# A change to a kernel

A Trainium2 kernel in raw Bass. Each change is traced through the code before it is run; then its result is given, and at the end why.

## The inputs

From the reference program:

~~~python
D_MODEL = 1024
BATCH = 1
SEQ = 512
DEPTH = 2
DEC_BATCH = 8
DEC_SEQ = 16
PAST_LEN = 1024
CHUNK = 64
N_MIXERS = 2
N_ATTN = (DEPTH + 1) // 2
N_GMLP = DEPTH // 2
N_HEADS = 8
HEAD_DIM = D_MODEL // N_HEADS
N_KV_HEADS = 2
ROPE_FRAC_DIV = 4
ROPE_THETA = 500000.0
N_IDX_HEADS = 8
IDX_DIM = 64
TOPK_MAX = 256
Q_BLOCK = 128
O_Q = N_HEADS * HEAD_DIM
O_K = O_Q + N_KV_HEADS * HEAD_DIM
O_V = O_K + N_KV_HEADS * HEAD_DIM
O_QI = O_V + N_IDX_HEADS * IDX_DIM
O_KI = O_QI + IDX_DIM
ATTN_PROJ = O_KI + N_IDX_HEADS
D_GM = D_MODEL
GM_GROUPS = 8
GM_CHUNK = 128
D_FF = 2816
CONV_W = 3
PLE_DIM = 256
EPS = 1e-6
NEG_INF = -1e30
kernel_name = 'hybrid_dsa_gmlp_streaming_step'
_drawn_inputs = setup_inputs
def setup_inputs(seed: int = 0) -> dict:
    key = jax.random.key(seed)
    ks = jax.random.split(key, 32)
    f32 = jnp.float32
    def nrm(k, shape, scale):
        return jax.random.normal(k, shape, f32) * scale
    def gain(k, shape):
        return 1.0 + 0.05 * jax.random.normal(k, shape, f32)
    return {
        'x_prompt': nrm(ks[0], (BATCH, SEQ, D_MODEL), 1.0),
        'x_sample': nrm(ks[1], (DEC_BATCH, DEC_SEQ, D_MODEL), 1.0),
        'cache_k': nrm(ks[2], (N_ATTN, DEC_BATCH, PAST_LEN, N_KV_HEADS, HEAD_DIM), 1.0),
        'cache_v': nrm(ks[3], (N_ATTN, DEC_BATCH, PAST_LEN, N_KV_HEADS, HEAD_DIM), 1.0),
        'cache_kidx': nrm(ks[4], (N_ATTN, DEC_BATCH, PAST_LEN, IDX_DIM), 1.0),
        'state_ffn_conv': nrm(ks[5], (DEPTH, DEC_BATCH, CONV_W - 1, 2 * D_FF), 1.0),
        'p_prompt': nrm(ks[6], (DEPTH, BATCH, SEQ, PLE_DIM), 1.0),
        'p_sample': nrm(ks[7], (DEPTH, DEC_BATCH, DEC_SEQ, PLE_DIM), 1.0),
        'norm_mix': gain(ks[8], (DEPTH, D_MODEL)),
        'attn_w_in': nrm(ks[9], (N_ATTN, D_MODEL, ATTN_PROJ), D_MODEL ** -0.5),
        'attn_q_norm': gain(ks[10], (N_ATTN, HEAD_DIM)),
        'attn_k_norm': gain(ks[11], (N_ATTN, HEAD_DIM)),
        'attn_w_out': nrm(ks[12], (N_ATTN, N_HEADS * HEAD_DIM, D_MODEL), (N_HEADS * HEAD_DIM) ** -0.5),
        'gmlp_w_in': nrm(ks[13], (N_GMLP, D_MODEL, 2 * D_GM), D_MODEL ** -0.5),
        'gmlp_v_norm': gain(ks[14], (N_GMLP, D_GM)),
        'gmlp_w_spatial': nrm(ks[15], (N_GMLP, GM_GROUPS, GM_CHUNK, GM_CHUNK), GM_CHUNK ** -0.5),
        'gmlp_b_spatial': gain(ks[16], (N_GMLP, GM_GROUPS, GM_CHUNK)),
        'gmlp_w_out': nrm(ks[17], (N_GMLP, D_GM, D_MODEL), D_GM ** -0.5),
        'norm_ffn': gain(ks[18], (DEPTH, D_MODEL)),
        'ffn_w_up': nrm(ks[19], (DEPTH, D_MODEL, 2 * D_FF), D_MODEL ** -0.5),
        'ffn_conv_w': nrm(ks[20], (DEPTH, CONV_W, 2 * D_FF), CONV_W ** -0.5),
        'ffn_conv_b': nrm(ks[21], (DEPTH, 2 * D_FF), 0.01),
        'ffn_w_down': nrm(ks[22], (DEPTH, D_FF, D_MODEL), D_FF ** -0.5),
        'norm_ple': gain(ks[23], (DEPTH, D_MODEL)),
        'ple_w_gate': nrm(ks[24], (DEPTH, D_MODEL, D_MODEL), D_MODEL ** -0.5),
        'ple_w_proj': nrm(ks[25], (DEPTH, PLE_DIM, D_MODEL), PLE_DIM ** -0.5),
    }
def setup_inputs(seed=0):
    import zlib
    import numpy as np
    out = dict(_drawn_inputs(seed))
    spreads = {}
    factors = {'attn_q_norm': 6.177, 'ffn_conv_b': 6.374, 'norm_ple': 5.291, 'gmlp_b_spatial': 2.678}
    for name, (base, spread) in spreads.items():
        noise = np.random.default_rng([zlib.crc32(name.encode()), seed]).standard_normal(out[name].shape)
        drawn = base * np.exp(spread * noise) if base else spread * noise
        out[name] = __import__('jax').numpy.asarray(drawn.astype(out[name].dtype))
    for name, factor in factors.items():
        out[name] = (out[name] * factor).astype(out[name].dtype)
    return out
~~~

## The kernel

This version passes the check below. Parts that the changes do not touch are left out, as marked.

~~~python
from contextlib import ExitStack
import concourse.bass as bass
from concourse import mybir
F32, F32R, BF16 = mybir.dt.float32, mybir.dt.float32r, mybir.dt.bfloat16
ACT = mybir.ActivationFunctionType
ALU = mybir.AluOpType
AX = mybir.AxisListType.X
P = 128
D = 1024
KC = D // P
TP, NB, TQ = 512, 8, 16
TS = NB * TQ
T = TP + TS
TT = T // P
PAST = 1024
KEYS = PAST + TQ
H, G, R = 8, 2, 4
# ... lines 18 to 22 left out
PC = 2
WU = 256
CONV_ROOM = 7424
EPS = 1e-6
SCALE = float(P) ** -0.5
NEG = -1e30
TAKEN = -3e38
# ... lines 30 to 38 stand in the diff
def counts(keys):
    return {k: n + 1 for n, k in enumerate(keys)}
def phases():
    out = [("qkv", [KC] * 9), ("attn_out", [KC] * 4)]
    for l in range(2):
        if l:
            out += [("gmlp_v", [KC] * 4), ("gmlp_u", [KC] * 4), ("gmlp_out", [KC] * 4)]
        for q, n in enumerate(PARTS):
# ... lines 47 to 49 left out
PH = phases()
UNITS = [(name, i, k) for name, ks in PH for i, k in enumerate(ks)]
# ... lines 52 to 54 left out
QI, KI, Q, KU, V = (0, 2), 1, 3, 7, 8
ZSTART = [ZQI, ZKI, ZQI + WU, ZQ, ZQ + WU, ZQ + 2 * WU, ZQ + 3 * WU, ZK, ZV]
INDEX_AFTER = 2
WKI = ZEND - ZKI
# ... lines 59 to 64 left out
def bass_hybrid_step(nc, weights, xT_in, pT_in, gains_in, qkgain_in, rope_in, ident_in, onehot_in, qeq_in,
                     keyT_in, val_in, kidxT_in, pastT_in, convw_in, vgain_in, spat_in, spat_s_in, sbias_in,
                     yT_out, k_out, v_out, ki_out, gv_out, conv_out):
    with ExitStack() as ctx:
        def sb(name, shape, dt=F32, stack=ctx):
            return stack.enter_context(nc.sbuf_tensor(name, shape, dt))
        def sem(name):
            return ctx.enter_context(nc.semaphore(name))
        with ExitStack() as ix:
# ... lines 74 to 76 left out
            bias_s = sb("bias_s", [P, KEYS], BF16, ix)
# ... lines 78 to 96 left out
        ident = sb("ident", [P, P])
        ident_b = sb("ident_b", [P, P], BF16)
        ones = sb("ones", [P, P])
        eps = sb("eps", [P, 1])
# ... lines 101 to 105 left out
        warm = sb("warm", [P, 1])
        at = ExitStack()
        qT = sb("qT", [P, H, T], F32, at)
        kT = sb("kT", [P, G, T], F32, at)
        vtok = sb("vtok", [P, TT, G * P], F32, at)
        qiT = sb("qiT", [P, HI // 2, TP], F32, at)
        q_smp = sb("q_smp", [P, NB, H * TQ], F32, at)
        qi_two = sb("qi_two", [P, NB // 2, P], F32, at)
        kiT = sb("kiT", [P, T], F32, at)
# ... lines 115 to 120 stand in the diff
        z = [sb(f"z{i}", [P, TT, WU], F32, pj) for i in range(2)]
        zs = sb("zs", [P, TT, WU], F32, pj)
        z_ki = sb("z_ki", [P, T], F32, pj)
        head_sq = z_ki[:, 0:P]
        rope = sb("rope", [P, TT, 48], F32, pj)
        qkgain = sb("qkgain", [P, 2, P], F32, pj)
        hstat = sb("hstat", [P, 3, TT * 2], F32, pj)
        rope_q = sb("rope_q", [P, 4, TT, 16], F32, pj)
        q_scale = sb("q_scale", [P, 1], F32, pj)
# ... lines 130 to 134 left out
        key_b = [sb(f"key_b{i}", [P, G, KEYS], F32, ad) for i in range(KV)]
        val_b = [sb(f"val_b{i}", [P, 9, G * P], F32, ad) for i in range(KV)]
        bias_p = [bias_p0] + [sb(f"bias_p{j}", [P, (j + 1) * P], BF16, ad) for j in range(1, 4)]
        onehot = sb("onehot", [P, NB * P], BF16, ad)
        probs = [sb(f"probs{i}", [P, KEYS], F32, ad) for i in range(2)]
# ... lines 140 to 154 left out
        a_hi = sb("a_hi", [P, KC, T], F32R)
        a_lo = sb("a_lo", [P, KC, T], F32R)
# ... lines 157 to 186 left out
        psum = ctx.enter_context(nc.psum_tensor("psum", [P, 8, 512], F32))
        flat = psum[:, :, :].rearrange("p b c -> p (b c)")
        NU = len(UNITS)
        FIRST = {name: BASE[name] for name, _ in PH}
# ... lines 191 to 204 left out
        product, n_product = sem("product"), counts([(u, j) for u in range(NU) for j in range(products_of[u])])
# ... lines 206 to 208 left out
        op_hi, n_op_hi = sem("op_hi"), counts(op_keys)
# ... lines 210 to 229 left out
        head_rms, n_head_rms = sem("head_rms"), counts(range(Q, V))
        head_inv, n_head_inv = sem("head_inv"), counts(range(Q, V))
        head_normed, n_head_normed = sem("head_normed"), counts(range(Q, V))
        z_done, n_z_done = sem("z_done"), counts(range(V))
        turned, n_turned = sem("turned"), counts([(i, e) for i in range(V) for e in range(1 if i == KI else 2)])
        turned_out, n_turned_out = sem("turned_out"), counts(list(n_turned))
        s_kout = sem("s_kout")
        s_vout = sem("s_vout")
# ... lines 238 to 253 left out
        w_rows_ready, n_w_rows_ready = sem("w_rows_ready"), counts([0])
        w_rows_turned, n_w_rows_turned = sem("w_rows_turned"), counts([0])
        w_sel_ready, n_w_sel_ready = sem("w_sel_ready"), counts([0])
        sel_done, n_sel_done = sem("sel_done"), counts(range(NB // 2))
# ... lines 258 to 267 stand in the diff
        exp_done, n_exp_done = sem("exp_done"), counts(range(NA))
        sum_inverse, n_sum_inverse = sem("sum_inverse"), counts(range(NA))
        pt_ready, n_pt_ready = sem("pt_ready"), counts(range(NA))
        pt_taken, n_pt_taken = sem("pt_taken"), counts(range(NA))
        out_ready, n_out_ready = sem("out_ready"), counts(range(NA))
        out_taken, n_out_taken = sem("out_taken"), counts(range(NA))
        o_scaled, n_o_scaled = sem("o_scaled"), counts(range(NA))
        o_turned, n_o_turned = sem("o_turned"), counts(range(NA))
        s_key = [sem(f"s_key{i}") for i in range(KV)]
        s_val = [sem(f"s_val{i}") for i in range(KV)]
        key_new, n_key_new = sem("key_new"), counts(range(NB))
# ... lines 279 to 309 left out
        def bank2(j, w):
            return psum[:, 2 * j:2 * j + 2, 0:w]
# ... lines 312 to 315 left out
        def f32(ap):
            return ap.bitcast(F32)
        def padded(ap, n):
# ... lines 319 to 324 stand in the diff
            eng.wait_ge(s_kout, 32)
        def lower_part(eng, u):
            if u in by_pool:
                eng.wait_ge(w_lo_pool, n_w_lo_pool[u])
            else:
                eng.wait_ge(w_lo_ready, n_w_lo_ready[u])
        @block.sync
        def _(sp):
# ... lines 333 to 347 left out
            sp.dma_start(ident[:, :], ident_in).then_inc(s_const, 16)
# ... lines 349 to 356 left out
            def load_kidx(m):
                for r in range(2):
                    rows = slice(DI * r, DI * r + DI)
                    sp.dma_start(kidx_b[m % 2][rows, 0:PAST], kidxT_in[m + 4 * r][rows]).then_inc(s_kidx[m % 2], 16)
# ... lines 361 to 363 left out
                load_unit(u)
            for m in range(2, NB // 2):
                sp.wait_ge(idx_s_ready, n_idx_s_ready[m - 2, 2, 1])
# ... lines 367 to 383 stand in the diff
            for l in range(2):
                if l:
                    sp.wait_ge(pads, n_pads[0, FC - 1])
                    sp.dma_start(pastT[:, :, :], pastT_in[:, 1]).then_inc(s_past, 16)
                first_ple = FIRST[f"ple{l}"]
                for u in range(done, first_ple):
# ... lines 390 to 393 left out
                    name, i, _ = UNITS[u - 1]
# ... lines 395 to 412 left out
        def index_pe(pe, turn):
# ... lines 414 to 451 left out
            for m in range(NB // 2):
                for c, (k0, w) in enumerate(chunks(KEYS)):
                    samples(m, c, k0, w)
                    if m:
                        sel(m - 1, c, k0, w)
                    if c:
# ... lines 458 to 506 stand in the diff
                                            ident[:, :])
                last.then_inc(pt_ready, 1)
            def weigh(s):
                kind, a, h = att[s]
                pe.wait_ge(pt_taken, n_pt_taken[s])
                if s >= 2:
                    pe.wait_ge(out_taken, n_out_taken[s - 2])
                o = psum[:, 6 + s % 2, :]
                if kind == "p":
                    for i in range(a + 1):
                        last = pe.matmul(o[:, 0:P], probsT[s % 2][:, i, :],
                                         vtok[:, i, P * (h // R):P * (h // R) + P], start=(i == 0), stop=(i == a))
                else:
                    pe.wait_ge(s_val[a % KV], 32 * (a // KV + 1))
                    for i in range(9):
                        m = P if i < 8 else TQ
                        for g in range(G):
                            last = pe.matmul(o[64 * g:64 * g + 64, 0:P], probsT[s % 2][0:m, i, 64 * g:64 * g + 64],
                                             val_b[a % KV][0:m, i, P * g:P * g + P], start=(i == 0), stop=(i == 8))
                last.then_inc(out_ready, 1)
            def turn_rows(s):
                pe.wait_ge(o_scaled, n_o_scaled[s])
# ... lines 529 to 542 stand in the diff
                if u - 1 in by_proj:
                    pe.wait_ge(proj_ready, n_proj_ready[int(UNITS[u - 1][0][3]), KC - 2 + j])
                elif u - 1 in by_act:
# ... lines 546 to 576 stand in the diff
                wl = w_lo(u)[:, 0:KC * w].rearrange("p (k c) -> p k c", k=KC)
                if u:
                    lower_part(pe, u)
                for j, tiles in enumerate((range(4), (4,))):
                    free(u, j)
                    if u == INDEX_AFTER + 1 and j:
                        pe.wait_ge(relu_p_ready, len(n_relu_p_ready))
                    if ready and j == 0:
                        for k in range(KC):
# ... lines 586 to 593 left out
                            for t in tiles:
                                out = psum[:, t // 2, WU * (t % 2):WU * (t % 2) + w]
                                for n, (x, ww) in enumerate(((hi, wh), (hi, wl), (lo, wh))):
                                    last = pe.matmul(out, x[:, k, P * t:P * t + P], ww[:, k, :],
                                                     start=(k == 0 and n == 0 and t % 2 == 0),
                                                     stop=(k == KC - 1 and n == 2 and t % 2 == 1),
                                                     skip_group_check=True)
                        last.then_inc(product, 1)
# ... lines 602 to 609 left out
                    last.then_inc(product, 1)
                    extra(u, j)
            def product_ki(u, hi, lo):
                wh = w_hi(u)[:, 0:KC * WKI].rearrange("p (k c) -> p k c", k=KC)
                wl = w_lo(u)[:, 0:KC * WKI].rearrange("p (k c) -> p k c", k=KC)
# ... lines 615 to 621 left out
                last.then_inc(product, 1)
# ... lines 623 to 628 left out
                last.then_inc(product, 1)
                extra(u, 1)
            def product_proj(u, l):
                wh = w_hi(u)[:, 0:PC * D].rearrange("p (k c) -> p k c", k=PC)
                wl = w_lo(u)[:, 0:PC * D].rearrange("p (k c) -> p k c", k=PC)
                lower_part(pe, u)
                pe.wait_ge(p_lo_ready, n_p_lo_ready[l])
                for c in range(KC):
# ... lines 637 to 646 left out
                    last.then_inc(product, 1)
# ... lines 648 to 677 left out
            def extra(u, j):
                name, i, _ = UNITS[u]
# ... lines 680 to 684 left out
                if name == "qkv" and i == KI + 1 and j == 0:
# ... lines 686 to 688 left out
                    pe.transpose(psum[:, 7, 0:P], w_rows[:, :], ident[:, :]).then_inc(w_rows_turned, 1)
# ... lines 690 to 700 left out
            def mix(n):
# ... lines 702 to 707 left out
                for t in range(TT):
                    o = 2048 + 1024 * (n % 2) + P * t
                    last = pe.matmul(flat[:, o:o + P], v_tok[:, t, P * n:P * n + P], spat[n % 2][:, t // 4, :],
                                     start=True, stop=True)
                last.then_inc(mix_ready, 1)
            def operand(stage):
                return lambda k: pe.wait_ge(op_lo, n_op_lo[stage, k])
            for i in range(9):
                if i == KI:
                    product_ki(i, a_hi_0, a_lo_0)
                else:
# ... lines 719 to 727 stand in the diff
                        product_a(FIRST["gmlp_v"] + i, a_hi, a_lo, operand("mix1") if i == 0 else None)
                    for i in range(4):
                        product_b(FIRST["gmlp_u"] + i, a_hi, a_lo, T // 2)
                    for i in range(4):
                        product_b(FIRST["gmlp_out"] + i, g_hi, g_lo, T // 2, operand("gate") if i == 0 else None)
                for q, n in enumerate(PARTS):
                    for i in range(n):
                        product_b(FIRST[f"up{l}{q}"] + i, up_hi[l], up_lo[l], 256,
                                  operand(f"ffn{l}") if q == i == 0 else None)
# ... lines 737 to 767 left out
        def take_scores_act(act):
            act.wait_ge(score_min, n_score_min[0])
            act.activation(score_s[:, :], flat[:, 2048:2048 + KEYS], ACT.Identity, bias=found[:, 0:1]).then_inc(score_taken, 1)
        def attention_act(act, split_hi):
            after_projection(act)
            def turn_out_probs(s):
                kind, a, h = att[s]
                act.wait_ge(pt_ready, n_pt_ready[s])
                if s >= 2:
# ... lines 777 to 783 stand in the diff
                    act.activation(probsT[s % 2][0:TQ, 8, :], flat[0:TQ, 2560:2688], ACT.Copy).then_inc(pt_taken, 1)
            def take_out(s):
                kind, a, h = att[s]
                act.wait_ge(out_ready, n_out_ready[s])
                if kind == "s" and a + KV < NB:
                    b = a + KV
                    act.dma_start(val_b[b % KV][:, 0:8, :], val_in[b]).then_inc(s_val[b % KV], 16)
                    act.dma_start(val_b[b % KV][0:TQ, 8, :], vtok[TQ * b:TQ * b + TQ, TT - 1, :]).then_inc(s_val[b % KV], 16)
                o = psum[:, 6 + s % 2, 0:P]
                act.wait_ge(sum_inverse, n_sum_inverse[s])
                act.activation(o_row[s % 2][:, :], o, ACT.Copy, scale=stat[:, 3, s:s + 1]).then_inc(o_scaled, 1)
            def take_turned(s):
                kind, a, h = att[s]
                act.wait_ge(o_turned, n_o_turned[s])
                o = psum[:, 6 + s % 2, P:2 * P]
                if kind == "p":
                    act.activation(qT[:, h, P * a:P * a + P], o, ACT.Copy).then_inc(out_taken, 1)
                else:
                    act.activation(qT[:, :, TP + TQ * a:TP + TQ * a + TQ], o.rearrange("p (h q) -> p h q", q=TQ), ACT.Copy)\
                       .then_inc(out_taken, 1)
            for s in range(NA + 3):
# ... lines 805 to 817 stand in the diff
                if s >= 3:
                    take_turned(s - 3)
                if 2 <= s < NA + 2:
                    take_out(s - 2)
        def gated_mlp_act(act, split_hi, root_col, root_row, operand_hi, square_x):
            for i in range(4):
# ... lines 824 to 830 left out
                for j, tiles in enumerate((range(4), (4,))):
                    act.wait_ge(product, n_product[u, j])
# ... lines 833 to 845 left out
            act.activation(rcol[:, 6, :], rcol[:, 5, :], ACT.Sqrt, bias=eps[:, 0:1], scale=1.0 / D).then_inc(v_rms, 1)
# ... lines 847 to 860 left out
        def _(act):
# ... lines 862 to 864 left out
            def split_hi(u):
# ... lines 866 to 869 left out
                if u >= 2:
                    act.wait_ge(product, n_product[u - 2, products_of[u - 2] - 1])
                act.activation(w_hi(u)[:, 0:n], w_raw[u % 2][:, 0:n], ACT.Copy).then_inc(w_hi_ready, 1)
            def operand_hi(stage, n, dst, src, gain=None):
                act.activation(dst[:, n, :], src, ACT.Copy, scale=1.0 if gain is None else gains[:, gain, n:n + 1])\
                   .then_inc(op_hi, 1)
# ... lines 876 to 880 left out
            def root_row(norm):
                act.wait_ge(row_sum, n_row_sum[norm])
                act.activation(rms[:, :].rearrange("p (a t) -> p a t", a=2), psum[:, 6:8, 0:T // 2], ACT.Sqrt,
                               bias=eps[:, 0:1], scale=1.0 / D).then_inc(row_rms, 1)
# ... lines 885 to 888 left out
            for n in range(KC):
                act.wait_ge(x_load[n], 16)
                operand_hi("mix0", n, a_hi_0, xT[:, n, :], 0)
                if n == 0:
                    act.wait_ge(s_w0, 16)
                    act.activation(w_hi(0)[:, 0:WU * KC // 2], w_raw[0][:, 0:WU * KC // 2], ACT.Copy).then_inc(w0_hi, 1)
# ... lines 895 to 905 left out
            act.activation(ident_b[:, :], ident[:, :], ACT.Copy).then_inc(s_const, 16)
# ... lines 907 to 915 left out
            def project(i):
# ... lines 917 to 926 left out
                if i == KI:
                    act.wait_ge(product, n_product[i, 0])
                    act.activation(halves(z_ki[0:WKI, :]), psum[0:WKI, 0:2, 0:T // 2], ACT.Copy).then_inc(free_act, 1)
                    act.wait_ge(product, n_product[i, 1])
# ... lines 931 to 937 left out
                for j, tiles in enumerate((range(4), (4,))):
                    act.wait_ge(product, n_product[i, j])
# ... lines 940 to 963 left out
            def turn_out(i, e):
                if (i, e) in n_turned:
                    act.wait_ge(turned, n_turned[i, e])
                    src = flat[:, 2048 + 1024 * e:2048 + 1024 * e + T]
# ... lines 968 to 976 left out
                    elif i in QI:
                        pair = i + e
                        act.activation(qiT[:, pair, :], src[:, 0:TP], ACT.Copy)
                        for half in range(2):
                            a, c = DI * half, DI * half + TQ * pair
                            for r in range(2):
                                last = act.activation(qi_two[DI * r:DI * r + DI, :, c:c + TQ],
                                                      src[a:a + DI, TP + 64 * r:TP + 64 * r + 64]
                                                      .rearrange("p (m q) -> p m q", q=TQ), ACT.Copy)
                    else:
# ... lines 987 to 1001 stand in the diff
                    act.wait_ge(free_dve, n_free_dve[FIRST["attn_out"] + i, n % 2])
                    operand_hi("ffn0", n, g_hi, xT[:, n, :], 1)
                    square_x("ffn0", n)
            for l in range(2):
                if l:
                    gated_mlp_act(act, split_hi, root_col, root_row, operand_hi, square_x)
                for q, np_ in enumerate(PARTS):
                    for i in range(np_):
# ... lines 1010 to 1028 left out
                        if i == 0 and q:
                            act.wait_ge(product, n_product[LAST[f"down{l}{q - 1}"], 1])
                        if i == 0 and not q:
                            act.wait_ge(product, n_product[LAST["gmlp_out" if l else "attn_out"], 1])
                        act.activation(hid_hi[l][:, i, :], hidden[:, :], ACT.Copy).then_inc(h_hi, 1)
                    for i in range(4):
                        split_hi(FIRST[f"down{l}{q}"] + i + 1)
                        if q == len(PARTS) - 1:
# ... lines 1037 to 1039 left out
                            for n in (2 * i, 2 * i + 1):
                                act.wait_ge(free_dve, n_free_dve[FIRST[f"down{l}{q}"] + i, n % 2])
                                square_x(f"ple{l}", n)
                                if n == 0:
                                    act.wait_ge(product, n_product[LAST[f"up{l}{q}"], 1])
                                operand_hi(f"ple{l}", n, up_hi[l], xT[:, n, :], 2 if l == 0 else 5)
                def take_proj(n):
                    act.wait_ge(product, n_product[FIRST[f"ple{l}"], n])
# ... lines 1048 to 1082 left out
        def mask_steps(dve, link):
            last = f32(guess[:, 0:1])
            def count_above():
                dve.tensor_scalar(found_eq[:, :], score_s[:, :], last, None, ALU.is_equal)
                link(dve.tensor_scalar(bias_s[:, :], score_s[:, :], last, 0.0, ALU.is_gt, ALU.add,
                                       accum_out=found[:, 2:3]))
            def rank_equal():
                dve.tensor_tensor_scan(found_rank[:, :], found_eq[:, :], found_eq[:, :], 0.0, ALU.add, ALU.bypass)
                link(dve.tensor_scalar(found[:, 3:4], found[:, 2:3], -1.0, float(TOPK_S), ALU.mult, ALU.add))
            def take_equal():
                link(dve.scalar_tensor_tensor(out=found_eq[:, :], in0=found_rank[:, :], scalar=found[:, 3:4],
                                              in1=found_eq[:, :], op0=ALU.is_le, op1=ALU.mult))
            def hide_samples():
# ... lines 1096 to 1102 stand in the diff
            def inverse_sum(s):
                dve.wait_ge(exp_done, n_exp_done[s])
                dve.reciprocal(stat[:, 3, s:s + 1], stat[:, 2, s:s + 1]).then_inc(sum_inverse, 1)
            def row_max(s):
# ... lines 1107 to 1132 stand in the diff
                    find([3])
# ... lines 1134 to 1142 stand in the diff
            def link(ins):
                links[0] += 1
                ins.then_inc(chain, 1)
                dve.wait_ge(chain, links[0])
            def split_lo(u):
# ... lines 1148 to 1153 left out
            def operand_lo(stage, n, hi, lo, src, gain=None):
                dve.wait_ge(op_hi, n_op_hi[stage, n])
                dve.scalar_tensor_tensor(out=lo[:, n, :], in0=src, scalar=1.0 if gain is None else gains[:, gain, n:n + 1],
                                         in1=f32(hi[:, n, :]), op0=ALU.mult, op1=ALU.subtract).then_inc(op_lo, 1)
            def inverse_col(norm):
                dve.wait_ge(col_sum, n_col_sum[norm])
                dve.tensor_scalar(rcol[:, 0, :], psum[:, 5, 0:TT], 1.0 / D, EPS, ALU.mult, ALU.add).then_inc(col_ms, 1)
# ... lines 1161 to 1177 left out
            for n in range(KC):
# ... lines 1179 to 1182 left out
                if n == 0:
                    dve.wait_ge(w0_hi, 1)
                    dve.tensor_tensor(w_lo(0)[:, 0:WU * KC // 2], w_raw[0][:, 0:WU * KC // 2],
                                      f32(w_hi(0)[:, 0:WU * KC // 2]), ALU.subtract).then_inc(w0_lo, 1)
                if n == 1:
                    dve.wait_ge(w_hi_ready, n_w_hi_ready[0])
                    dve.tensor_tensor(w_lo(0)[:, WU * KC // 2:], w_raw[0][:, WU * KC // 2:],
                                      f32(w_hi(0)[:, WU * KC // 2:]), ALU.subtract).then_inc(w_lo_ready, 1)
# ... lines 1191 to 1209 left out
            def find(tiles):
                for j in tiles:
                    last = dve.max(best[:, j, :], score_p[j][:, :])
                link(last)
            def mark(tiles):
                for j in tiles:
                    last = dve.match_replace(score_p[j][:, :], best[:, j, :], score_p[j][:, :], TAKEN)
                link(last)
            def sum_heads(n):
# ... lines 1219 to 1221 left out
                src, acc, wcol = relu_p[n % 2][:, 0:w], score_p[j][:, :], wi[:, j, h:h + 1]
                if h == 0:
                    ins = dve.tensor_scalar(acc, src, wcol, None, ALU.mult)
                else:
                    dve.wait_ge(summed_heads, n_summed_heads[n - 1])
                    ins = dve.scalar_tensor_tensor(out=acc, in0=src, scalar=wcol, in1=acc, op0=ALU.mult, op1=ALU.add)
# ... lines 1228 to 1231 left out
            count_above, rank_equal, take_equal, hide_samples = mask_steps(dve, link)
            def project(i):
# ... lines 1234 to 1251 left out
                if i == V:
                    link(dve.memset(bias_p[0][:, :], 0.0))
                    dve.memset(bias_p[0][0:64, 64:P], NEG).then_inc(bias_ready, 1)
# ... lines 1255 to 1260 left out
                if Q <= i:
                    zh = zz[:, :, :].rearrange("p t (h d) -> p (t h) d", d=P)
                    dve.wait_ge(head_rms, n_head_rms[i])
                    dve.reciprocal(hstat[:, 2, :], hstat[:, 1, :]).then_inc(head_inv, 1)
# ... lines 1265 to 1270 stand in the diff
                        rotate(zz, 2, P, 16, 0).then_inc(z_done, 1)
                        return
                    if i == Q:
                        dve.wait_ge(rope_q_ready, 4)
# ... lines 1275 to 1290 left out
            def index_dve():
# ... lines 1292 to 1304 left out
                dve.wait_ge(sel_done, len(n_sel_done))
                dve.tensor_reduce(found[:, 0:1], flat[:, 2048:2048 + KEYS], AX, ALU.min, negate=True).then_inc(score_min, 1)
                link(dve.memset(guess[:, 0:1], 1 << 30))
            for i in range(9):
# ... lines 1309 to 1318 stand in the diff
                xn = halves(xT[:, n, :])
                dve.tensor_tensor(xn, bank2(j, T // 2), xn, ALU.add).then_inc(free_dve, 1)
            for i in range(4):
                split_lo(FIRST["attn_out"] + i + 1)
                for j in range(2):
                    add_product(FIRST["attn_out"] + i, j, 2 * i + j)
                for n in (2 * i, 2 * i + 1):
                    operand_lo("ffn0", n, g_hi, g_lo, xT[:, n, :], 1)
            for l in range(2):
                if l:
# ... lines 1329 to 1339 left out
                    for i in range(4):
# ... lines 1341 to 1343 left out
                        for j in range(2):
                            n = 2 * i + j
                            dve.wait_ge(product, n_product[u, j])
# ... lines 1347 to 1370 left out
                for q, np_ in enumerate(PARTS):
                    for i in range(np_):
# ... lines 1373 to 1381 left out
                        for j in range(2):
                            dve.wait_ge(product, n_product[u, j])
# ... lines 1384 to 1417 left out
                for i in range(4):
                    u = FIRST[f"ple{l}"] + 1 + i
                    split_lo(u + 1)
                    for j in range(2):
                        dve.wait_ge(product, n_product[u, j])
# ... lines 1423 to 1453 left out
        def _(pool):
            pool.memset(ones[:, :], 1.0).then_inc(s_const_pool, 1)
            pool.memset(eps[:, :], EPS).then_inc(s_const_pool, 1)
            def add_squares(norm):
                for n in range(KC):
# ... lines 1459 to 1470 left out
                    else:
                        ins = pool.tensor_tensor(square_sum[:, :], square_sum[:, :], square[:, k % 2, :], ALU.add)
# ... lines 1473 to 1488 left out
            pool.dma_start(ki_out[0:TP].rearrange("(t p) c -> p t c", p=P), z[KI % 2][:, 0:4, 0:DI]).then_inc(s_kiout, 16)
            pool.dma_start(ki_out[TP:T], z[KI % 2][:, 4, 0:DI]).then_inc(s_kiout, 16)
            pool.wait_ge(turned_out, n_turned_out[KI, 0])
            pool.wait_ge(pool_zero, n_pool_zero["w_sel"])
            for m in range(NB // 2):
                if m >= 2:
                    pool.wait_ge(idx_s_ready, n_idx_s_ready[m - 2, 2, 1])
                for r in range(2):
                    rows, c = slice(DI * r, DI * r + DI), TP + TQ * (m + 4 * r)
                    ins = pool.tensor_copy(kidx_b[m % 2][rows, PAST:KEYS], kiT[rows, c:c + TQ])
                ins.then_inc(kidx_new, 1)
            pool.wait_ge(z_done, n_z_done[KU])
            pool.dma_start(k_out[0:TP].rearrange("(t p) c -> p t c", p=P), z[KU % 2][:, 0:4, :]).then_inc(s_kout, 16)
            pool.dma_start(k_out[TP:T], z[KU % 2][:, 4, :]).then_inc(s_kout, 16)
            pool.wait_ge(free_act, n_free_act[V, 1])
            pool.dma_start(v_out[0:TP].rearrange("(t p) c -> p t c", p=P), vtok[:, 0:4, :]).then_inc(s_vout, 16)
            pool.dma_start(v_out[TP:T], vtok[:, 4, :]).then_inc(s_vout, 16)
# ... lines 1506 to 1513 stand in the diff
                    gated_mlp_pool(pool)
                    add_squares("ffn1")
                pool.wait_ge(free_dve, n_free_dve[FIRST["gmlp_out" if l else "attn_out"], 0])
# ... lines 1517 to 1542 left out
            pool.wait_ge(s_vout, 32)
            pool.wait_ge(s_kiout, 32)
def kernel(**inputs):
# ... lines 1546 to 1590 left out
    onehot = np.zeros((P, NB, P), np.float32)
# ... lines 1592 to 1644 left out
~~~

## The check

Each version is built for the chip and then run in the instruction-level simulator with its race detector on. The run must end, and the outputs must be finite and agree with the reference within bounds. A version can fail by a data race, a semaphore race, a deadlock, NaN or inf, wrong values, a read of memory that it has not written, or a refusal by the build. The simulator fills memory that was never written with NaN and refuses most reads of bytes that still belong to an earlier tile. The race detector takes semaphore waits and drains, with what follows from them, as order. Queue order serves between TensorE's matmuls and transposes, except in the row-tile case below; on another engine it does not order a compute instruction's write after an earlier compute instruction's read, whatever the distance. It also counts as data races, when nothing orders them, two engines on one PSUM bank and 32-partition quadrant, reads included; two matmuls from different row tiles of one tiling mode into one bank and quadrant; and two Pool instructions in which different Q7 cores both read or both write the same 16 partitions, the cores being counted from each operand's start partition. A wait on an engine's compute instruction covers its earlier compute instructions. Most reads of SBUF or PSUM bytes last written under another tensor's name are refused, padding included.

## Change 1, to the kernel above

~~~diff
--- before.py
+++ after.py
@@ -30,9 +30,10 @@
 TOPK_P, TOPK_S = 128, 256
 KV = 3
 BITS = {3: (7, 2), 4: (4, 2), 5: (4, 2), 6: (4, 2), 7: (4, 0)}
-PAIR_ROUNDS = (2, 2, 3, 2, 2, 3, 2, 0)
-LONG_ROUNDS = (1, 3, 4, 7)
-LONG_ROUNDS_P = (1, 2, 4, 5, 7, 8, 9, 10, 11, 12, 13, 14)
+PAIR_ROUNDS = (1, 1, 2) + (1,) * 12 + (0,)
+LONG_ROUNDS = (3, 7, 11, 15)
+LONG_ROUNDS_P = (1, 2, 4, 5, 7, 8, 9, 10, 12, 13, 14)
+OPENED = ((0, 1), (2, 3), (4,), ())
 ZQ, ZK, ZV, ZQI, ZKI, ZW, ZEND = 0, 1024, 1280, 1536, 2048, 2112, 2120
 PADW = 2 + TP + NB * (2 + TQ) + 16
 CW = TP + NB * (2 + TQ)
@@ -115,6 +116,7 @@
         wi = sb("wi", [P, TT, HI], F32, at)
         pj = ExitStack()
         w_hi_0 = [sb(f"w_hi_0{i}", [P, KC * WU], F32R, pj) for i in range(2)]
+        sb("key_room", [P, 2 * (G * KEYS - KC * WU)], F32, pj)
         w_lo_0 = [sb(f"w_lo_0{i}", [P, KC * WU], F32R, pj) for i in range(2)]
         a_hi_0 = sb("a_hi_0", [P, KC, T], F32R, pj)
         a_lo_0 = sb("a_lo_0", [P, KC, T], F32R, pj)
@@ -258,10 +260,11 @@
         counted, n_counted = sem("counted"), counts(range(30, -1, -1))
         score_min, n_score_min = sem("score_min"), counts([0])
         score_taken, n_score_taken = sem("score_taken"), counts([0])
-        att = [("p", 0, h) for h in range(H)] + [("s", b, 0) for b in range(NB)]
+        att = [item for i in range(NB) for item in (("p", 0, i), ("s", i, 0))]
         att += [("p", j, h) for j in range(1, 4) for h in range(H)]
         NA = len(att)
-        S0, S1 = H, H + NB
+        S1 = 2 * NB
+        smp = [2 * b + 1 for b in range(NB)]
         bias_ready, n_bias_ready = sem("bias_ready"), counts(["p0", "s", "p1", "p2", "p3"])
         logits, n_logits = sem("logits"), counts(range(NA))
         neg_max, n_neg_max = sem("neg_max"), counts(range(NA))
@@ -319,6 +322,24 @@
             return ap[:, TP:TP + n * (TQ + 2)].rearrange("p (i e) -> p i e", e=TQ + 2)[:, :, 0:2]
         def chunks(width, size=512):
             return [(c, min(size, width - c)) for c in range(0, width, size)]
+        def key_of(b):
+            return (b + 1) % KV
+        def beside(s):
+            return s <= S1 and att[s][0] == "p"
+        def last_user(s):
+            if beside(s):
+                return s - 2 if s == S1 else s - 4
+            return max(s - 3, S1 if (s - S1) % 3 == 2 else S1 - 1)
+        def score_bank(s):
+            if beside(s):
+                o = P + P * (s // 2 % 2) if s < S1 else P
+                return psum[:, 2, o:o + P * (att[s][1] + 1)]
+            return psum[:, (s - S1) % 3, 0:P * (att[s][1] + 1)]
+        def turned_bank(s):
+            if beside(s):
+                o = P + P * (s // 2 % 2) if s < S1 else P
+                return psum[:, 5, o:o + P * (att[s][1] + 1)]
+            return psum[:, 3 + (s - S1) % 3, 0:P * (att[s][1] + 1)]
         def after_projection(eng):
             eng.wait_ge(free_act, n_free_act[LAST["qkv"], 1])
             eng.wait_ge(turned_out, len(n_turned_out))
@@ -367,17 +388,20 @@
                 load_kidx(m)
             for u in range(INDEX_AFTER + 4, FIRST["attn_out"] + 2):
                 load_unit(u)
+            sp.wait_ge(product, n_product[KU, 1])
+            sp.dma_start(key_b[key_of(0)][:, :, 0:PAST], keyT_in[0]).then_inc(s_key[key_of(0)], 16)
             after_projection(sp)
             for b in range(NB):
                 if b >= KV:
-                    sp.wait_ge(logits, n_logits[S0 + b - KV])
-                sp.dma_start(key_b[b % KV][:, :, 0:PAST], keyT_in[b]).then_inc(s_key[b % KV], 16)
+                    sp.wait_ge(logits, n_logits[smp[b - KV]])
                 if b == 0:
                     sp.dma_start(onehot[:, :], onehot_in).then_inc(s_onehot, 16)
+                else:
+                    sp.dma_start(key_b[key_of(b)][:, :, 0:PAST], keyT_in[b]).then_inc(s_key[key_of(b)], 16)
                 if b < KV:
                     sp.dma_start(val_b[b][:, 0:8, :], val_in[b]).then_inc(s_val[b], 16)
                     sp.dma_start(val_b[b][0:TQ, 8, :], vtok[TQ * b:TQ * b + TQ, TT - 1, :]).then_inc(s_val[b], 16)
-            sp.wait_ge(logits, n_logits[S1 - 1])
+            sp.wait_ge(logits, n_logits[smp[NB - 1]])
             for n0 in (0, KC // 2):
                 sp.dma_start(xT[:, n0:n0 + KC // 2, :], xT_in[:, n0:n0 + KC // 2, :]).then_inc(s_xr, 16)
             done = FIRST["attn_out"] + 2
@@ -458,49 +482,48 @@
                         head_pair(PAIRS_AHEAD + 2 * m + c - 1)
             for c, (k0, w) in enumerate(chunks(KEYS)):
                 sel(NB // 2 - 1, c, k0, w)
-        def attention_pe(pe):
+        def attention_pe(pe, open_output):
             pe.wait_ge(free_act, n_free_act[LAST["qkv"], 1])
             pe.wait_ge(turned_out, len(n_turned_out))
             def scores(s):
                 kind, a, h = att[s]
                 if kind == "p":
-                    if S1 <= s < S1 + 3:
-                        pe.wait_ge(exp_done, n_exp_done[S1 - 1])
-                    elif s >= 3:
-                        pe.wait_ge(exp_done, n_exp_done[s - 3])
+                    if s >= 4:
+                        pe.wait_ge(exp_done, n_exp_done[last_user(s)])
                     if h == 0:
                         pe.wait_ge(bias_ready, n_bias_ready[f"p{a}"])
-                    w = P * (a + 1)
-                    pe.matmul(psum[:, s % 3, 0:w], ident_b[:, :], bias_p[a][:, :], start=True, stop=False)
-                    pe.matmul(psum[:, s % 3, 0:w], qT[:, h, P * a:P * a + P], kT[:, h // R, 0:w],
+                    out = score_bank(s)
+                    pe.matmul(out, ident_b[:, :], bias_p[a][:, :], start=True, stop=False)
+                    pe.matmul(out, qT[:, h, P * a:P * a + P], kT[:, h // R, 0:P * (a + 1)],
                               start=False, stop=True).then_inc(logits, 1)
                     return
-                pe.wait_ge(exp_done, n_exp_done[s - 1])
-                if a == 0:
+                if a:
+                    pe.wait_ge(exp_done, n_exp_done[s - 2])
+                else:
                     pe.wait_ge(bias_ready, n_bias_ready["s"])
                     pe.wait_ge(s_onehot, 16)
-                pe.wait_ge(s_key[a % KV], 16 * (a // KV + 1))
+                pe.wait_ge(s_key[key_of(a)], 16 * (a // KV + 1))
                 pe.wait_ge(key_new, n_key_new[a])
                 for c, (k0, w) in enumerate(chunks(KEYS)):
                     pe.matmul(psum[:, c, 0:w], onehot[:, P * a:P * a + P], bias_s[:, k0:k0 + w],
                               start=True, stop=False, skip_group_check=True)
+                for c, (k0, w) in enumerate(chunks(KEYS)):
                     for g in range(G):
                         last = pe.matmul(psum[64 * g:64 * g + 64, c, 0:w],
                                          q_smp[:, a, 64 * g:64 * g + 64],
-                                         key_b[a % KV][:, g, k0:k0 + w], start=False, stop=True, skip_group_check=True)
+                                         key_b[key_of(a)][:, g, k0:k0 + w], start=False, stop=True, skip_group_check=True)
                 last.then_inc(logits, 1)
             def turn_probs(s):
                 kind, a, h = att[s]
                 pe.wait_ge(exp_done, n_exp_done[s])
                 if kind == "p":
-                    if S1 <= s < S1 + 3:
-                        pe.wait_ge(pt_taken, n_pt_taken[S1 - 1])
-                    elif s >= 3:
-                        pe.wait_ge(pt_taken, n_pt_taken[s - 3])
+                    if s >= 4:
+                        pe.wait_ge(pt_taken, n_pt_taken[last_user(s)])
                     for i in range(a + 1):
-                        last = pe.transpose(psum[:, 3 + s % 3, P * i:P * i + P], probs[s % 2][:, P * i:P * i + P], ident[:, :])
+                        last = pe.transpose(turned_bank(s)[:, P * i:P * i + P], probs[s % 2][:, P * i:P * i + P], ident[:, :])
                 else:
-                    pe.wait_ge(pt_taken, n_pt_taken[s - 1])
+                    if a:
+                        pe.wait_ge(pt_taken, n_pt_taken[s - 2])
                     for i in range(9):
                         m = P if i < 8 else TQ
                         last = pe.transpose(flat[0:m, 1536 + P * i:1536 + P * i + P], probs[s % 2][:, P * i:P * i + m],
@@ -529,14 +552,18 @@
                 pe.transpose(psum[:, 6 + s % 2, P:2 * P], o_row[s % 2][:, :], ident[:, :]).then_inc(o_turned, 1)
             scores(0)
             for s in range(NA + 3):
+                if s < S1 and att[s][0] == "s" and s >= 2:
+                    weigh(s - 2)
                 if 1 <= s <= NA:
                     turn_probs(s - 1)
-                if 2 <= s < NA + 2:
-                    weigh(s - 2)
                 if s >= 3:
                     turn_rows(s - 3)
+                if 2 <= s < NA + 2 and not (s < S1 and att[s][0] == "s"):
+                    weigh(s - 2)
                 if s + 1 < NA:
                     scores(s + 1)
+                if s >= NA - 1:
+                    open_output(OPENED[s - NA + 1])
         @block.tensor
         def _(pe):
             def free(u, j):
@@ -546,31 +573,39 @@
                     pe.wait_ge(free_act, n_free_act[u - 1, j])
                 elif u >= 1:
                     pe.wait_ge(free_dve, n_free_dve[u - 1, j])
-            def product_b(u, hi, lo, split, ready=None):
+            def part_b(u, hi, lo, split, j, ks, ready=None):
                 K = UNITS[u][2]
                 wh = w_hi(u)[:, 0:K * WU].rearrange("p (k c) -> p k c", k=K)
                 wl = w_lo(u)[:, 0:K * WU].rearrange("p (k c) -> p k c", k=K)
+                for k in ks:
+                    if ready and j == 0:
+                        ready(k)
+                    for n, (w, x) in enumerate(((wh, hi), (wh, lo), (wl, hi))):
+                        for bank, t0, t1 in ((0, 0, split), (1, split, T)):
+                            last = pe.matmul(psum[:, 2 * j + bank, 0:t1 - t0], w[:, k, P * j:P * j + P],
+                                             x[:, k, t0:t1], start=(k == 0 and n == 0),
+                                             stop=(k == K - 1 and n == 2))
+                return last
+            def product_b(u, hi, lo, split, ready=None, opened=0):
+                K = UNITS[u][2]
                 lower_part(pe, u)
-                def part(j, ks):
-                    for k in ks:
-                        if ready and j == 0:
-                            ready(k)
-                        for n, (w, x) in enumerate(((wh, hi), (wh, lo), (wl, hi))):
-                            for bank, t0, t1 in ((0, 0, split), (1, split, T)):
-                                last = pe.matmul(psum[:, 2 * j + bank, 0:t1 - t0], w[:, k, P * j:P * j + P],
-                                                 x[:, k, t0:t1], start=(k == 0 and n == 0),
-                                                 stop=(k == K - 1 and n == 2))
-                    return last
                 kept = {"down": 1, "gmlp": 2}.get(UNITS[u][0][:4], 0) if ready else 0
                 if kept:
                     for j in range(2):
                         free(u, j)
-                        part(j, range(K - kept))
+                        part_b(u, hi, lo, split, j, range(K - kept), ready)
                 for j in range(2):
                     if not kept:
                         free(u, j)
-                    part(j, range(K - kept, K) if kept else range(K)).then_inc(product, 1)
+                    ks = range(K - kept, K) if kept else range(opened if j == 0 else 0, K)
+                    part_b(u, hi, lo, split, j, ks, ready).then_inc(product, 1)
                     extra(u, j)
+            def open_output(ks):
+                u = FIRST["attn_out"]
+                lower_part(pe, u)
+                free(u, 0)
+                if ks:
+                    part_b(u, a_hi, a_lo, T // 2, 0, ks, operand("attn"))
             def product_a(u, hi, lo, ready=None):
                 w = WIDTH[u]
                 wh = w_hi(u)[:, 0:KC * w].rearrange("p (k c) -> p k c", k=KC)
@@ -719,9 +754,10 @@
                     product_a(i, a_hi_0, a_lo_0, operand("mix0") if i == 0 else None)
                 if i == INDEX_AFTER:
                     index_pe(pe, turn)
-            attention_pe(pe)
+            attention_pe(pe, open_output)
             for i in range(4):
-                product_b(FIRST["attn_out"] + i, a_hi, a_lo, T // 2, operand("attn") if i == 0 else None)
+                product_b(FIRST["attn_out"] + i, a_hi, a_lo, T // 2, operand("attn") if i == 0 else None,
+                          opened=sum(map(len, OPENED)) if i == 0 else 0)
             for l in range(2):
                 if l:
                     for i in range(4):
@@ -777,7 +813,7 @@
                     act.wait_ge(out_ready, n_out_ready[s - 2])
                 if kind == "p":
                     w = a + 1
-                    src = psum[:, 3 + s % 3, 0:P * w].rearrange("p (i r) -> p i r", r=P)
+                    src = turned_bank(s).rearrange("p (i r) -> p i r", r=P)
                     act.activation(probsT[s % 2][:, 0:w, :], src, ACT.Copy).then_inc(pt_taken, 1)
                 else:
                     act.activation(probsT[s % 2][:, 0:8, :], flat[:, 1536:2560].rearrange("p (i r) -> p i r", r=P), ACT.Copy)
@@ -805,13 +841,13 @@
                 if s < NA:
                     kind, a, h = att[s]
                     w = P * (a + 1) if kind == "p" else KEYS
-                    src = psum[:, s % 3, 0:w] if kind == "p" else flat[:, 0:w]
+                    src = score_bank(s) if kind == "p" else flat[:, 0:w]
                     act.wait_ge(neg_max, n_neg_max[s])
                     if s >= 2:
                         act.wait_ge(pt_ready, n_pt_ready[s - 2])
                     act.activation(probs[s % 2][:, 0:w], src, ACT.Exp, bias=stat[:, 1, s:s + 1],
                                    accum_out=stat[:, 2, s:s + 1]).then_inc(exp_done, 1)
-                if s == NA - 3:
+                if s == S1 - 3:
                     split_hi(FIRST["attn_out"])
                 if 1 <= s <= NA:
                     turn_out_probs(s - 1)
@@ -987,15 +1023,12 @@
                         last = act.activation(kiT[:, :], src, ACT.Copy)
                     last.then_inc(turned_out, 1)
             for i in range(9):
+                if i == V:
+                    act.activation(warm[:, :], eps[:, :], ACT.Exp)
                 project(i)
                 if i == INDEX_AFTER:
                     index_act(act, turn_out, lambda: take_scores_act(act))
-            act.activation(warm[:, :], eps[:, :], ACT.Exp)
             attention_act(act, split_hi)
-            act.wait_ge(out_taken, len(n_out_taken))
-            act.wait_ge(s_vout, 32)
-            for n in range(KC):
-                operand_hi("attn", n, a_hi, qT[:, n, :])
             for i in range(4):
                 split_hi(FIRST["attn_out"] + i + 1)
                 for n in (2 * i, 2 * i + 1):
@@ -1096,7 +1129,7 @@
                 link(dve.tensor_tensor(found_eq[:, :], found_eq[:, :], bias_s[:, :], ALU.add))
                 dve.tensor_scalar(bias_s[:, :], found_eq[:, :], 0.5, NEG, ALU.is_lt, ALU.mult).then_inc(bias_ready, 1)
             return count_above, rank_equal, take_equal, hide_samples
-        def attention_dve(dve, link, split_lo, find, mark, hide_samples):
+        def attention_dve(dve, link, split_lo, operand_lo, find, mark, hide_samples):
             def hide(j):
                 link(dve.tensor_scalar(bias_p[j][:, :], score_p[j][:, :], TAKEN / 2, NEG, ALU.is_gt, ALU.mult))
                 dve.memset(bias_p[j][0:64, P * j + 64:P * j + P], NEG).then_inc(bias_ready, 1)
@@ -1107,26 +1140,27 @@
                 if s:
                     inverse_sum(s - 1)
                 kind, a, h = att[s]
-                src = psum[:, s % 3, 0:P * (a + 1)] if kind == "p" else flat[:, 0:KEYS]
+                src = score_bank(s) if kind == "p" else flat[:, 0:KEYS]
                 dve.wait_ge(logits, n_logits[s])
                 dve.tensor_reduce(stat[:, 1, s:s + 1], src, AX, ALU.max, negate=True).then_inc(neg_max, 1)
-            row_max(0)
-            row_max(1)
+            def operand_attn(h):
+                dve.wait_ge(out_taken, n_out_taken[NA - H + h])
+                dve.tensor_copy(a_hi[:, h, :], qT[:, h, :]).then_inc(op_hi, 1)
+                operand_lo("attn", h, a_hi, a_lo, qT[:, h, :])
             hide_samples()
-            for s in range(2, S0):
+            for s in range(S1):
                 row_max(s)
-            after_projection(dve)
-            for b in range(NB):
-                row_max(S0 + b)
-                for _ in range(PAIR_ROUNDS[b]):
+                for _ in range(PAIR_ROUNDS[s]):
                     find([1, 2])
                     mark([1, 2])
-                if b == NB - 2:
+                if s == S1 - 2:
+                    after_projection(dve)
                     hide(1)
                     hide(2)
-                if b in LONG_ROUNDS:
+                if s in LONG_ROUNDS:
                     find([3])
                     mark([3])
+            dve.wait_ge(s_vout, 32)
             for s in range(S1, NA):
                 row_max(s)
                 if s - S1 in LONG_ROUNDS_P:
@@ -1134,9 +1168,12 @@
                     mark([3])
                 if s == S1 + 2 * H - 1:
                     hide(3)
-                if s == NA - 3:
                     split_lo(FIRST["attn_out"])
+                if s >= NA - 4:
+                    operand_attn(s - NA + 4)
             inverse_sum(NA - 1)
+            for h in range(4, H):
+                operand_attn(h)
         @block.vector
         def _(dve):
             links = [0]
@@ -1265,6 +1302,8 @@
                     search(dve, link, range(left - 1, left - 1 - late, -1))
                     if i == KU:
                         count_above()
+                        find([3])
+                        mark([3])
                     dve.wait_ge(head_normed, n_head_normed[i])
                     if i == KU:
                         link(dve.tensor_tensor(zh, zh, qkgain[:, 1, :].unsqueeze(1).broadcast_to([P, 2 * TT, P]), ALU.mult))
@@ -1309,10 +1348,7 @@
                 project(i)
                 if i == INDEX_AFTER:
                     index_dve()
-            attention_dve(dve, link, split_lo, find, mark, hide_samples)
-            dve.wait_ge(s_vout, 32)
-            for n in range(KC):
-                operand_lo("attn", n, a_hi, a_lo, qT[:, n, :])
+            attention_dve(dve, link, split_lo, operand_lo, find, mark, hide_samples)
             dve.wait_ge(s_xr, 32)
             def add_product(u, j, n):
                 dve.wait_ge(product, n_product[u, j])
@@ -1506,8 +1542,8 @@
             after_projection(pool)
             for b in range(NB):
                 if b >= KV:
-                    pool.wait_ge(logits, n_logits[S0 + b - KV])
-                pool.tensor_copy(key_b[b % KV][:, :, PAST:KEYS], kT[:, :, TP + TQ * b:TP + TQ * b + TQ]).then_inc(key_new, 1)
+                    pool.wait_ge(logits, n_logits[smp[b - KV]])
+                pool.tensor_copy(key_b[key_of(b)][:, :, PAST:KEYS], kT[:, :, TP + TQ * b:TP + TQ * b + TQ]).then_inc(key_new, 1)
             add_squares("ffn0")
             for l in range(2):
                 if l:
~~~

### Trace

1. The hunks, in order.
   - Constants: `PAIR_ROUNDS` becomes 16 long, the long rounds are re-dealt, and `OPENED` is new.
   - `key_room`: 64 floats inside the `pj` stack.
   - `att`: prompt tile 0 heads and samples interleaved; `S1`, `smp`.
   - `key_of`: new key slots; `beside`, `last_user`, `score_bank`, `turned_bank`: new PSUM places for prompt items.
   - Sync: `key_b[key_of(0)]` loads early, after `product[KU, 1]`.
   - PE: waits of `scores` and `turn_probs`, step order, `open_output`, `part_b`.
   - ACT: sources renamed, `split_hi(attn_out)` earlier, the `warm` Exp moved, the attn operand loop and its waits on `out_taken` and `s_vout` removed.
   - DVE: one loop over `S1`, an extra find and mark of tile 3 at `KU`, `operand_attn`.
   - Pool: `smp` and `key_of` in the `key_b` tail copy.

2. Round counts. `PAIR_ROUNDS` sums to 1+1+2+12+0 = 16, and the old tuple also sums to 16. Tile 3 gets 1 at `KU`, 4 from `LONG_ROUNDS` and 11 from `LONG_ROUNDS_P`, 16 against the old 4+12. The last long round is at offset 14, and `hide(3)` comes at offset 15. These agree.

3. `key_room`. `G * KEYS` = 2080 and `KC * WU` = 2048, so the pad is 64 floats. With both stacks at one base, `w_hi_0[0]` holds floats 0 to 2048, `w_hi_0[1]` 2048 to 4096, and the pad 4096 to 4160. `key_b[1]` holds 2080 to 4160. `key_of(0)` = 1, so the early load lands on `w_hi_0[1]` and the pad only. The wait on product 7 (`KU`) retires that buffer if units alternate by parity; the definition of `w_hi` and the opening of `ad` are left out. Nothing printed contradicts it.

4. Key slots. `key_of(b)` = 1, 2, 0, 1, ... and sample b reuses the slot of b-3 after `logits[smp[b - KV]]`. `s_key` reaches 16·(a//3+1). For b = 3 this is slot 1 at 32. Sound.

5. Score banks. Is any bank shared by a prompt item and a sample?
   - Sample: `psum[:, c, 0:w]` over `chunks(1040)` gives bank 0 (512), bank 1 (512) and bank 2 columns 0 to 16.
   - Prompt item beside it: `psum[:, 2, o:...]` with o = 128 or 256, bank 2 again.
   - Columns are disjoint, but all 128 partitions and the bank are the same. By the Trainium skill (PSUM page), two engines in one bank and quadrant at once collide even at disjoint columns, reads included. Each PE write to bank 2 must therefore be ordered against the DVE and ACT reads of the other item.

6. First trips by hand. `att` = p0h0, s0, p0h1, s1, ...
   - PE calls `scores(0)`: bank 2, columns 128 to 256, `logits` = 1.
   - PE step s=0: `turn_probs`, `turn_rows` and `weigh` are all skipped by their conditions. Then `scores(1)`, sample a = 0, takes the else branch: `bias_ready["s"]` (2), `s_onehot`, `s_key[1]` 16, `key_new` 1. It then writes banks 0, 1 and 2.
   - DVE: `hide_samples()`, which raises `bias_ready` to 2, then `row_max(0)`, which waits `logits` ≥ 1 and reads bank 2 columns 128 to 256 through `score_bank(0)`.
   - ACT: exp(0) reads the same columns after `neg_max[0]`.
   - Question: does anything put these reads before the chunk-2 write of `scores(1)`? `bias_ready["s"]` precedes `row_max(0)` on DVE. `s_onehot` and `s_key` come from loads, and `key_new` from Pool. None follows `neg_max[0]` or `exp_done[0]`. The old line `pe.wait_ge(exp_done, n_exp_done[s - 1])` supplied that order, and now `exp_done[s - 2]` stands only under `if a:`. So the write and both reads are unordered.

7. Second trip, to see whether the first is an edge case.
   - PE step 1: `turn_probs(0)` waits `exp_done` ≥ 1, then `scores(2)`: `s >= 4` is false and h = 1, so there is no wait. It writes bank 2 columns 256 to 384.
   - DVE `row_max(1)` reads `flat[:, 0:KEYS]`, which includes bank 2 columns 0 to 16, once `logits` ≥ 2; ACT exp(1) reads the same.
   - Nothing makes PE wait for `neg_max[1]` or `exp_done[1]`.

8. Middle and last trips.
   - PE step 7: `weigh(5)`, `turn_probs(6)` waits `exp_done[6]`, then `scores(8)` waits `exp_done[last_user(8)]` = `exp_done[4]`. Sample 7's `row_max` and exp read bank 2 meanwhile. Open again.
   - s = 16 = S1: `last_user` is 14, columns 128 to 384, while sample 15 is being read. Open.
   - Between DVE and ACT the bank is guarded: `row_max(s)` starts with `inverse_sum(s - 1)`, which waits `exp_done[s - 1]`. Only the PE side lacks the order.

9. Turned banks. Sample transposes cover flat 1536 to 2688, so bank 5 columns 0 to 128 on partitions 0 to 15; prompt items use bank 5 from column 128.
   - Odd steps: `weigh(s - 2)` comes first and waits `pt_taken` of the sample, so the prompt transpose follows that copy.
   - Even steps, for example step 2: `turn_probs(1)` waits `exp_done[1]` only. ACT runs exp(1) before `turn_out_probs(0)`, so ACT's read of bank 5 for item 0 may still run. `weigh(0)`, which waits `pt_taken[0]`, comes after. This is unordered too, in quadrant 0.

10. `operand_attn` and the waits.
   - `op_hi` is now raised by DVE for "attn". ACT raises "ffn0" only after `free_dve` of `attn_out`, which follows those, so the counts stay ordered.
   - DVE after `row_max(NA-4)` waits `out_taken[NA-8]`. ACT reaches that at its step NA-5, needing only `row_max(NA-5)`. No cycle.
   - `a_hi` is written while the last items run; its place relative to the `ad` buffers is left out.
   - The removed ACT wait on `s_vout` is now held by DVE before its `S1` loop, and later ACT stages follow DVE increments.
   - `open_output` uses banks 0 and 1 from step NA-1. `operand("attn")` waits `op_lo` for k = 0 onwards, not `exp_done[NA-1]`. NA = 40: item 39 uses bank (39-16)%3 = 2, item 38 bank 1, item 37 bank 0; `turn_probs(38)` has waited `exp_done[38]`. Closed.

11. Step order on PE. `weigh(s)` needs `out_taken[s - 2]`, whose `turn_rows` was issued a step earlier, and ACT reaches it without a later PE step. No deadlock is seen.

12. Weighing. The earliest fault is step 6: from the very first sample, PE writes bank 2 while DVE and ACT may read it, and the pattern recurs for all eight pairs. Bank 5 adds a second instance. Values may come out right in simulation because the columns are disjoint, but the check counts unordered accesses of two engines to one bank and quadrant as a data race. The forecast is a PSUM bank conflict.

Verdict before the run: it fails with a data race (chance of passing: 6 in 100).

### Result

The version failed with a data race.

~~~text
PsumBankConflict: PSUM bank conflict (core 0): PE WRITE(psum) and the earlier Activation READ(psum) both use PSUM bank 2, partitions 0-31, and nothing orders them: the earlier instruction is Activation instruction #259 and engine PE is only synchronized with Activation instructions through #258.
Prior Instruction I-12378 : ACT Activation wait:S[neg_max]>=1 out=[dt.float32@probs0_set:[[1040, 128], [1, 128]], dt.float32@stat_set+80:[[160, 128], [1, 1]]] in=[dt.float32@psum_set+1152:[[4096, 128], [1, 128]], dt.float32@stat_set+40:[[160, 128], [1, 1]], 1, 0] func=ActivationFunctionType.Exp  update:S[exp_done]++1
Current Instruction I-1691 :  PE Matmult out=[dt.float32@psum_set+1024:[[4096, 128], [1, 16]]] in=[dt.bfloat16@bias_s_set+1024:[[1040, 128], [1, 16]], dt.bfloat16@onehot_set:[[1024, 128], [1, 128]]] start_tensor_calc=True stop_tensor_calc=False tile_size=(128, 128) tile_position=(0, 0) 
~~~

## Trying a fix

Step 6 found it: the Exp at `psum_set+1152` is exp(0), the 16-column matmul at +1024 is sample 0's third chunk, both in bank 2. Steps 7 to 9 name its siblings. Columns differ, so only waits on item s - 1 for banks 2 and 5 cure them.

~~~diff
--- before.py
+++ after.py
@@ -329,5 +329,5 @@
         def last_user(s):
             if beside(s):
-                return s - 2 if s == S1 else s - 4
+                return s - 1
             return max(s - 3, S1 if (s - S1) % 3 == 2 else S1 - 1)
         def score_bank(s):
@@ -489,5 +489,5 @@
                 kind, a, h = att[s]
                 if kind == "p":
-                    if s >= 4:
+                    if s:
                         pe.wait_ge(exp_done, n_exp_done[last_user(s)])
                     if h == 0:
@@ -506,4 +506,6 @@
                 pe.wait_ge(key_new, n_key_new[a])
                 for c, (k0, w) in enumerate(chunks(KEYS)):
+                    if c == 2:
+                        pe.wait_ge(exp_done, n_exp_done[s - 1])
                     pe.matmul(psum[:, c, 0:w], onehot[:, P * a:P * a + P], bias_s[:, k0:k0 + w],
                               start=True, stop=False, skip_group_check=True)
@@ -518,5 +520,5 @@
                 pe.wait_ge(exp_done, n_exp_done[s])
                 if kind == "p":
-                    if s >= 4:
+                    if s:
                         pe.wait_ge(pt_taken, n_pt_taken[last_user(s)])
                     for i in range(a + 1):
@@ -527,4 +529,6 @@
                     for i in range(9):
                         m = P if i < 8 else TQ
+                        if i == 8:
+                            pe.wait_ge(pt_taken, n_pt_taken[s - 1])
                         last = pe.transpose(flat[0:m, 1536 + P * i:1536 + P * i + P], probs[s % 2][:, P * i:P * i + m],
                                             ident[:, :])
~~~

Every PE write to bank 2 now follows `exp_done[s - 1]`, hence also that item's row maximum, and every write to bank 5 follows `pt_taken[s - 1]`. Both counts are reached from earlier PE steps, so no cycle appears, and samples still start banks 0, 1, 3 and 4 early. The remaining risk is a second fault in left-out placement: `a_hi`, `w_hi` of `attn_out`, or the early `key_b[1]` load, which the first message would have hidden. Chance of passing: 77 in 100.

The patched version passed the check.

The pass confirms the waits end the reported race; no hunk was run alone, nor the patched version on a chip. It cures the fault, giving up the overlap of bank 2 and bank 5 writes with the neighbour's reads. "every PE write to bank 2" and "every write to bank 5" hold for items 1 to 16 only: item 18 waits on 16, item 21 on 18. "only waits on item s - 1" overstates: `weigh` already ordered the bank 5 writes of prompt items 2 to 14.

## Why change 1 failed

The deciding rule comes from the check and the message, and the Trainium skill's PSUM page agrees: two engines on one bank and 32-partition quadrant need order, disjoint columns or not. The original kernel's `pe.wait_ge(exp_done, n_exp_done[s - 1])` protected the sample writes; the change left `exp_done[s - 2]`, under `if a:`. A chip would be harmed if the accesses coincide: that page measures `PSUM_COLLISION` and wrong reads.

The trace in hindsight. Step 6 decided it, with the exact pair the message names. One slip in step 8: "Sample 7's" and "sample 15" are items 7 and 15, which are samples 3 and 7, since `smp` holds 2b+1. The missing order there is real, though no run reported it.

Step 9's second fault, bank 5, was not reached by the first run: `turn_probs(1)` does not wait on `pt_taken[0]`. The patched version waits on `pt_taken[s - 1]` before a sample's last transpose. Step 9's rule for odd steps is false at step 17: `s < S1` fails there, so `turn_probs(16)` comes before `weigh(15)` and had waited only on `exp_done[16]` and `pt_taken[14]`, which left its bank 5 write unordered against ACT's copy of item 15. The new `last_user(16)` closes that too.

Step 3 rested partly on left-out lines (`w_hi`, where `ad` opens), and step 10 leaves the place of `a_hi` open; the pass of the patched version, whose patch does not touch those lines, supports both in the simulator.

To carry over. When a change puts two pieces of work into different columns of one PSUM bank, check that waits, or what follows from them, order every two accesses by different engines to a shared bank and 32-partition quadrant, reads included. Here the missing order was that of PE's writes after the other engines' reads of the neighbouring item.
